# A change to a kernel

A Trainium2 kernel in Tile. Each change is traced through the code before it is run; then its result is given, and at the end why.

## The inputs

From the reference program:

~~~python
D_MODEL = 1024
BATCH = 1
SEQ = 1024
DEPTH = 1
D_MIX = D_MODEL
POOL_WINDOWS = (2, 4, 8, 16)
POOL_GROUPS = len(POOL_WINDOWS)
POOL_CH = 64
POOL_WIDTH = POOL_GROUPS * POOL_CH
MAX_WIN = max(POOL_WINDOWS)
HGRN_WIDTH = D_MIX - POOL_WIDTH
HGRN_HEAD_DIM = 128
HGRN_HEADS = HGRN_WIDTH // HGRN_HEAD_DIM
CHUNK = 64
D_FF = 4 * D_MODEL
RMS_EPS = 1e-5
IN_WIDTH = POOL_WIDTH + 4 * HGRN_WIDTH
GRID_W = 64
NA_HEADS = 8
NA_HEAD_DIM = 64
D_ATTN = NA_HEADS * NA_HEAD_DIM
NA_KH = 8
NA_KW = 16
Q_BLOCK_W = 16
K_BLOCK_W = 2 * NA_KW
N_COL_BLOCKS = GRID_W // Q_BLOCK_W
CONV_CH = 512
CONV_K = 31
D_FF_2 = 2816
FFN_CONV_K = 3
D_IN = 3 * D_ATTN + 2 * CONV_CH + 2 * D_MODEL
EPS = 1e-6
NEG = -1e30
_drawn_inputs = setup_inputs
def setup_inputs(seed=0):
    out = dict(first_inputs(seed))
    for name, value in second_inputs(seed + 1).items():
        if name != "x":
            out[name + "_2"] = value
    return out
def setup_inputs(seed=0):
    import zlib
    import numpy as np
    out = dict(_drawn_inputs(seed))
    spreads = {}
    factors = {'b_in_2': 7.935,
     'rpb_2': 7.892,
     'conv_dw_b_2': 8.0,
     'conv_ln_b_2': 21.567,
     'ffn_dw_b_2': 7.827,
     'conv_ln_g_2': 2.672}
    for name, (base, spread) in spreads.items():
        noise = np.random.default_rng([zlib.crc32(name.encode()), seed]).standard_normal(out[name].shape)
        drawn = base * np.exp(spread * noise) if base else spread * noise
        out[name] = __import__('jax').numpy.asarray(drawn.astype(out[name].dtype))
    for name, factor in factors.items():
        out[name] = (out[name] * factor).astype(out[name].dtype)
    return out
~~~

## The kernel

This version passes the check below. Parts that the changes do not touch are left out, as marked.

~~~python
from contextlib import ExitStack, contextmanager
import numpy as np
import concourse.bass as bass
import concourse.tile as tile
from concourse import mybir
F32 = mybir.dt.float32
F32R = mybir.dt.float32r
BF16 = mybir.dt.bfloat16
U8 = mybir.dt.uint8
AF = mybir.ActivationFunctionType
ALU = mybir.AluOpType
AX = mybir.AxisListType
P = 128
T = 1024
HN = 512
D = 1024
EPS1 = 1e-5
EPS2 = 1e-6
POOL_W = (2, 4, 8, 16)
LEVELS = (64, 32, 16, 8, 4, 2)
VECS = [
    ("g_mix", 8), ("lb", 6), ("g_hgrn", 6), ("pool_s", 2), ("g_mlp", 8), ("g_fin", 8),
# ... lines 23 to 26 left out
VOFF = {}
# ... lines 28 to 31 left out
NV = _o
HP_EVAC, HP_PREP, CONV_LATE = 300, 400, 1000
CH = ((0, 512), (512, 768), (768, 1024))
FB = dict(f=3, q=3, g=3)
ORDER = ("f0+q0 p0 v0 f1 g0 a00 c00 b00 a01 c01 b01 q1 a10 c10 g1 b10 a11 c11 f2 b11 v1 q2 g2 a20 c20 b20 f3 a21 c21 b21 q3 g3 "
         "a30 c30 b30 v2 a31 c31 f4 q4 g4 b31 a40 c40 b40 f5 q5 a41 c41 g5 b41 a50 c50 b50 a51 c51 p1 b51")
SQ = 1
KS = (2, 3, 4, 5, 0, 1, 6, 7)
CN = (5, 6, 8, 9)
OUTS = (((0, 1), (2, 3), (4, 5), (6, 7)), ((0, 1, 2, 3), (4, 5, 6, 7)), ((0, 1), (2, 3), (4, 5), (6, 7)))
ORD = (0, 1, 1, 1, 2, 2, 2, 2)
WA = 3
EA = "vvvvvvgg"
MA = (2, 2)
PA = (2, 2, 1)
SKEW = 2
SB = 4
FILL = (("cb0", "ca0", "q1", "k1"), ("cb1", "ca1", "q2", "k2"), ("cb2", "ca2", "q3", "k3"), ("cb3", "ca3"))
PG = (4, 6, 3, 3)
PAIRED = (0, 4, 1, 5, 2, 6, 3, 7)
LEAD, TRAIL = 2, 2
LEAD2 = 2
class Body:
    def __init__(self, ctx, tc, A):
        self.ctx, self.tc, self.nc, self.A = ctx, tc, tc.nc, A
        self.n = 0
        self.build()
    def nm(self, s="t"):
        self.n += 1
        return f"{s}_{self.n}"
    def pool(self, name, **kw):
        kw.setdefault("bufs", 1)
        if kw.get("space") != bass.MemoryType.DRAM:
            kw.setdefault("reuse_waits", "tile")
        return self.tc.tile_pool(name=name, **kw)
    def half(self, pool, tag, bufs=None, dt=F32):
        return pool.tile([P, HN], dt, tag=tag, name=self.nm(tag), **({} if bufs is None else dict(bufs=bufs)))
    def vec(self, name, i=0, n=1):
        return self.vecs[:, VOFF[name] + i:VOFF[name] + i + n]
    @contextmanager
    def psum(self, g, m=None, tag="m"):
        self.pmt = tag
        self.pmb = m or 8 - g
        with self.pool("pg", bufs=g, space=bass.MemoryType.PSUM) as self.pg, \
                self.pool("pm", bufs=8 - g, space=bass.MemoryType.PSUM) as self.pm:
            yield
    def eng(self, i):
        return self.nc.vector if EA[i] == "v" else self.nc.gpsimd
    def w_seq(self, seq):
        self.seq, self.wpos, self.wready = seq, 0, []
    def w_prep(self):
        nc = self.nc
        i = self.wpos + len(self.wready)
        with self.tc.high_priority(offset=HP_PREP):
            self.w_prep_(i)
    def w_prep_(self, i):
        nc = self.nc
        key, src = self.seq[i]
        if key[0] == "st":
            return self.st_prep(key, *src)
        raw = self.wp.tile([P, D], F32, tag="wraw", name=self.nm("wraw"), bufs=2)
        if key == ("p", 0):
            hi, lo = (self.xp.tile([P, D], F32R, tag=n, name=self.nm(n)) for n in ("whx", "wlx"))
        elif key[:2] == ("dn2", 5):
            hi, lo = self.big(self.H0, F32R, "whi"), self.big(self.H0, F32R, "wlo")
        else:
            hi = self.wp.tile([P, D], F32R, tag="whi", name=self.nm("whi"), bufs=2)
            lo = self.wp.tile([P, D], F32R, tag="wlo", name=self.nm("wlo"), bufs=2)
        nc.sync.dma_start(out=raw, in_=src)
        nc.scalar.activation(out=hi, in_=raw, func=AF.Copy)
        nc.vector.tensor_tensor(out=lo, in0=raw, in1=hi.bitcast(F32), op=ALU.subtract)
        self.wready.append((key, hi, lo))
    def st_prep(self, key, a1, a2):
        nc, ws = self.nc, self.ws
        tt = lambda o, a, b, op: nc.vector.tensor_tensor(out=o, in0=a, in1=b, op=op)
        raw = self.wp.tile([P, D], F32, tag="wraw", name=self.nm("wraw"), bufs=2)
        hi = self.wp.tile([P, D], F32R, tag="whi", name=self.nm("whi"), bufs=2)
        lo = self.wp.tile([P, D], F32R, tag="wlo", name=self.nm("wlo"), bufs=2)
        nu, ns, summed = self.wsb
        U = ws.tile([P, 2, HN], F32, tag="U", name=self.nm("U"), bufs=nu)
        A = ws.tile([P, HN], F32, tag="A", name=self.nm("A"), bufs=nu)
        V = ws.tile([P, 2, HN], F32, tag="V", name=self.nm("V"), bufs=1)
        nc.sync.dma_start(out=raw, in_=a1)
        nc.sync.dma_start(out=U[:, 1, :], in_=a2[:, 0:HN])
        nc.sync.dma_start(out=A, in_=a2[:, HN:D])
        if summed:
            nc.scalar.activation(out=hi, in_=raw, func=AF.Copy)
            nc.scalar.activation(out=lo, in_=hi.bitcast(F32), func=AF.Copy, scale=-1.0)
            nc.gpsimd.dma_start(out=lo, in_=a1, accum_op=ALU.add)
        else:
            nc.scalar.activation(out=hi, in_=raw, func=AF.Copy)
            tt(lo, raw, hi.bitcast(F32), ALU.subtract)
        tt(U[:, 0, :], U[:, 1, :], A, ALU.add)
        tt(V, U, raw[:, 0:HN].rearrange("p (o m) -> p o m", o=1).to_broadcast([P, 2, HN]), ALU.subtract)
        W = dict(A11=(hi[:, 0:HN], lo[:, 0:HN]), A12=(hi[:, HN:D], lo[:, HN:D]))
        for n, a in (("S2", V[:, 0, :]), ("S1", U[:, 0, :]), ("S3", V[:, 1, :]), ("A22", A), ("S4", V[:, 0, :])):
            if n == "S4":
                tt(a, raw[:, HN:D], a, ALU.subtract)
            sh = ws.tile([P, HN], F32R, tag="sh", name=self.nm("sh"), bufs=ns)
            sl = ws.tile([P, HN], F32R, tag="sl", name=self.nm("sl"), bufs=ns)
            nc.scalar.activation(out=sh, in_=a, func=AF.Copy)
            tt(sl, a, sh.bitcast(F32), ALU.subtract)
            W[n] = (sh, sl)
        W = {n: tuple(t.rearrange("p (k m) -> p k m", k=4) for t in w) for n, w in W.items()}
        self.wready.append((key, W, None))
    def factors(self, j, xr, g, pool, TA, TB):
        nc = self.nc
# ... lines 139 to 141 left out
        a, b = slice(0, HN), slice(HN, T)
        sub = lambda o, p, q: nc.vector.tensor_tensor(out=o, in0=p, in1=q, op=ALU.subtract)
        sub(y[:, b], x[:, b], y[:, b])
        sub(x[:, b], x[:, b], x[:, a])
        sub(x[:, a], x[:, a], y[:, b])
        sub(y[:, a], y[:, a], x[:, a])
        self.split(pool, x, dst=TA[j])
        self.split(pool, y, dst=TB[j])
    def right(self, h, TA, TB):
        half = lambda ts, c: [tuple(t[:, c * HN:c * HN + HN] for t in tt) for tt in ts]
        return dict(B11=half(h[:4], 0), B21=half(h[4:], 0), B22=half(h[4:], 1),
                    T2=half(TA, 0), T1=half(TA, 1), T4=half(TB, 0), T3=half(TB, 1))
    def strassen(self, keys, R, ends, tail):
        nc = self.nc
        def prod(p, w, x, first):
            for k in range(4):
                (wh, wl), (xh, xl) = w, x[k]
                for j, (a, b) in enumerate(((wh, xh), (wh, xl), (wl, xh))):
                    nc.tensor.matmul(out=p, lhsT=a[:, k, :], rhs=b, start=first and k == 0 and j == 0,
                                     stop=k == 3 and j == 2, skip_group_check=True)
        def keep(p):
            t = self.wa.tile([P, HN], F32, tag="abc", name=self.nm("abc"), bufs=self.wsb[1])
            with self.tc.high_priority(offset=HP_EVAC):
                nc.scalar.activation(out=t, in_=p, func=AF.Copy)
            return t
        def end(*a):
            with self.tc.high_priority(offset=HP_EVAC):
                ends(*a)
        bank = lambda: self.pg.tile([P, HN], F32, tag="g", name=self.nm("pg"))
        old = None
        for key in list(keys) + [None]:
            if key:
                W, _ = self.w_get(key)
                x, y, z = bank(), bank(), bank()
                prod(x, W["A11"], R["B11"], True)
                a = keep(x)
            else:
                tail()
            if old:
                k0, W0, x0, y0, b0, c0 = old
                prod(x0, W0["A22"], R["T4"], False)
                end(k0, 1, 0, x0, None)
            if key:
                prod(z, W["A12"], R["B21"], True)
                end(key, 0, 0, z, a)
            if old:
                prod(y0, W0["S4"], R["B22"], False)
                end(k0, 0, 1, y0, b0)
            if key:
                prod(x, W["S2"], R["T2"], False)
                b = keep(x)
                prod(y, W["S1"], R["T1"], True)
                prod(x, W["S3"], R["T3"], False)
                c = keep(x)
                end(key, 1, 1, y, c)
                old = (key, W, x, y, b, c)
    def w_get(self, key, ahead=1):
        while len(self.wready) < 1 + ahead and self.wpos + len(self.wready) < len(self.seq):
            self.w_prep()
        k, hi, lo = self.wready.pop(0)
        assert k == key, (k, key)
        self.wpos += 1
        return hi, lo
    def gemm(self, pairs, hs, p=None):
        nc = self.nc
        if p is None:
            p = self.pg.tile([P, HN], F32, tag="g", name=self.nm("pg"))
        n = len(pairs)
        for i, ((wh, wl), (xh, xl)) in enumerate(pairs):
            for j, (w, x) in enumerate(((wh, xh), (wh, xl), (wl, xh))):
                nc.tensor.matmul(out=p, lhsT=w, rhs=x[:, hs], start=(i == 0 and j == 0),
                                 stop=(i == n - 1 and j == 2))
        return p
    def held(self, key, X, evac, first, ahead):
        ps = []
        self.unit(key, X, lambda *a: ps.append(a), ahead=ahead)
        first()
        for a in ps:
            evac(*a)
    def unit(self, key, X, evac, order=None, tag="g", ahead=1):
        hi, lo = self.w_get(key, ahead)
        hi = hi.rearrange("p (k m) -> p k m", k=8)
        lo = lo.rearrange("p (k m) -> p k m", k=8)
        ks = order or range(8)
        for h in range(2):
            hs = slice(h * HN, h * HN + HN)
            p = None if tag == "g" else self.pm.tile([P, HN], F32, tag=tag, name=self.nm("pg"), bufs=MA[0])
            p = self.gemm([((hi[:, k, :], lo[:, k, :]), X[k]) for k in ks], hs, p)
            evac(h, hs, p)
    def pieces(self, key, X, evac, n):
        nc = self.nc
        hi, lo = (t.rearrange("p (k m) -> p k m", k=8) for t in self.w_get(key))
        done = 0
        for h in range(2):
            hs = slice(h * HN, h * HN + HN)
            p = self.pg.tile([P, HN], F32, tag="g", name=self.nm("pg"))
            for k in range(8):
                xh, xl = X[k]
                for j, (w, x) in enumerate(((hi, xh), (hi, xl), (lo, xh))):
                    nc.tensor.matmul(out=p, lhsT=w[:, k, :], rhs=x[:, hs], start=(k == 0 and j == 0), stop=(k == 7 and j == 2))
                    done += 1
                    if k == 7 and j == 2:
# ... lines 244 to 247 left out
    def big(self, pool, dt=F32, name="h"):
        return pool.tile([P, T], dt, tag="h", name=self.nm(name), bufs=16)
    def two_units(self, keys, X, evacs, order=range(8)):
        nc = self.nc
        w = [tuple(t.rearrange("p (k m) -> p k m", k=8) for t in self.w_get(key, ahead=1 - i)) for i, key in enumerate(keys)]
        ps = [[self.pg.tile([P, HN], F32, tag="g", name=self.nm("pg")) for h in range(2)] for _ in keys]
# ... lines 254 to 262 left out
        for u in range(2):
            for h in range(2):
                with self.tc.high_priority(offset=HP_EVAC):
                    evacs[u](h, slice(h * HN, h * HN + HN), ps[u][h])
    def split(self, pool, src, g=None, dst=None, eng=None):
        nc = self.nc
        hi, lo = dst or (self.big(pool, F32R, "hi"), self.big(pool, F32R, "lo"))
        if g is None:
            nc.scalar.activation(out=hi, in_=src, func=AF.Copy)
            (eng or nc.vector).tensor_tensor(out=lo, in0=src, in1=hi.bitcast(F32), op=ALU.subtract)
        else:
            self.last_hi = nc.scalar.activation(out=hi, in_=src, func=AF.Copy, scale=g)
            nc.vector.scalar_tensor_tensor(out=lo, in0=src, scalar=g, in1=hi.bitcast(F32),
                                           op0=ALU.mult, op1=ALU.subtract)
        return hi, lo
    def newton_rstd(self, pool, out, ss, shape, scale, eps, tag):
# ... lines 279 to 282 left out
        else:
            v = pool.tile(shape, F32, tag=tag + "v", name=self.nm("rv"))
            t = pool.tile(shape, F32, tag=tag + "t", name=self.nm("rt"))
# ... lines 286 to 291 left out
        nc.vector.tensor_tensor(out=out, in0=out, in1=t, op=ALU.mult)
    def sumsq(self, pool, acc, src, first, scale=None, eng=None):
        nc = self.nc
        eng = eng or nc.gpsimd
        if first:
            nc.scalar.activation(out=acc, in_=src, func=AF.Square, **({} if scale is None else dict(scale=scale)))
        else:
            q = pool("sq")
            nc.scalar.activation(out=q, in_=src, func=AF.Square, **({} if scale is None else dict(scale=scale)))
            eng.tensor_tensor(out=acc, in0=acc, in1=q, op=ALU.add)
    def bcast_sum(self, acc, h):
        p = self.pm.tile([P, HN], F32, tag=self.pmt, name=self.nm("pss"), bufs=self.pmb)
        self.nc.tensor.matmul(out=p, lhsT=self.ones, rhs=acc[:, h * HN:h * HN + HN], start=True, stop=True)
        return p
    def build(self):
        ctx, tc, nc, A = self.ctx, self.tc, self.nc, self.A
        E = ctx.enter_context
        self.cp = E(self.pool("cp"))
        self.wp = E(self.pool("wp"))
        self.H0 = E(self.pool("H0"))
        cp = self.cp
        nc.scalar.preload_act_table_set("natural_log_exp_and_others")
        self.vecs = cp.tile([P, NV], F32, tag="vecs", name="vecs")
        with tc.high_priority(offset=4 * HP_PREP):
            nc.sync.dma_start(out=self.vecs, in_=A["vecs"])
        self.ident = cp.tile([P, P], F32, tag="ident", name="ident")
        self.ones = cp.tile([P, P], F32, tag="ones", name="ones")
        nc.vector.memset(self.ones, 1.0)
        self.w_seq(self.sequence())
        x1 = E(self.tc.tile_pool(name="dr", bufs=1, space=bass.MemoryType.DRAM))
        self.xbd = x1.tile([8, P, T], F32, tag="xb", name="xbd")
        self.rfd = x1.tile([P, T], F32, tag="rf", name="rfd")
        self.yd = x1.tile([4, P, T], F32, tag="yd", name="yd")
        self.vd = x1.tile([T, 512], F32, tag="vd", name="vd")
        self.xd = [x1.tile([P, T], F32, tag=f"xd{m}", name=f"xd{m}") for m in range(8)]
        self.x2d = [x1.tile([P, T], F32, tag=f"xe{m}", name=f"xe{m}") for m in range(8)]
        self.ad2 = [x1.tile([P, T], F32, tag=f"ae{m}", name=f"ae{m}") for m in range(22)]
        self.ad = [x1.tile([P, T], F32, tag=f"ad{m}", name=f"ad{m}") for m in range(32)]
        with self.psum(PG[0], MA[1]):
            self.block1_mixer()
        self.H1 = E(self.pool("H1"))
# ... lines 333 to 335 left out
    def sequence(self):
        A = self.A
        seq = []
# ... lines 339 to 350 left out
        W = A["w_in2"]
# ... lines 352 to 360 left out
        up2 = lambda r: [(("up2", j), A["w_up2"][j]) for i in r for j in (i, 22 + i)]
# ... lines 362 to 368 left out
    def merge_order(n):
        g = lambda *ms: [("gate", m) for m in ms]
        w = lambda *ms: [("out", m) for m in ms]
        if n == "ga":
            return g(0, 1, 2, 3) + w(0, 1) + g(4, 5) + w(2) + g(6, 7) + w(3)
        return g(0, 1) + w(0) + g(2, 3) + w(1) + g(4, 5) + w(2) + g(6, 7) + w(3)
    G2 = [(0, 2), (2, 6), (6, 10), (10, 14), (14, 18), (18, 22)]
    def block1_mixer(self):
        tc, nc, A = self.tc, self.nc, self.A
        with ExitStack() as ctx:
            E = ctx.enter_context
            ap = E(self.pool("ap"))
            self.ap = ap
            self.mask = cp_mask = ap.tile([P, 8, P], U8, tag="mask", name="mask")
            self.seg = ap.tile([P, HN], F32, tag="seg", name="seg")
            self.PTs = []
            for i in range(2):
                t = ap.tile([P, HN], F32, tag=f"PT{i}", name=f"PT{i}")
# ... lines 387 to 389 left out
            X = []
            self.rB = self.cp.tile([P, T], F32, tag="rB", name="rB1")
            self.rT = ap.tile([P, 8], F32, tag="rT", name="rT1")
            with self.pool("xp") as xp:
                acc = xp.tile([P, T], F32, tag="acc", name="acc")
# ... lines 395 to 397 left out
                for k in range(8):
                    xt = xp.tile([P, T], F32, tag="xt", name=self.nm("xt"), bufs=8)
# ... lines 400 to 409 left out
                hm = xp.tile([P, 8, P], F32, tag="hm", name="hm")
                nc.sync.dma_start(out=hm, in_=A["hmask"])
                nc.gpsimd.tensor_copy(out=cp_mask, in_=hm)
                t4 = lambda n: xp.tile([P, T], F32, tag="sq", name=self.nm("sq"), bufs=3)
# ... lines 414 to 419 left out
                pt = self.pm.tile([P, HN], F32, tag="m", name="ptok", bufs=self.pmb)
# ... lines 421 to 424 left out
            lbt = cp_lb = ap.tile([P, 4, 6], F32, tag="lbt", name="lbt")
# ... lines 426 to 459 left out
    def hgrn_v(self, p, X):
# ... lines 461 to 463 left out
        V = self.ap.tile([P, 2080], F32, tag="V", name=self.nm("V"), bufs=2)[:, 0:2048].rearrange("p (j v) -> p j v", j=8)
        for j in range(8):
            if j % 2 == 0:
                ps = self.pg.tile([P, 2, 256], F32, tag="g", name=self.nm("pv"))
# ... lines 468 to 477 left out
    def hgrn_evac(self, hd, kind):
        nc, tp = self.nc, self.tp
        def evac(h, hs, p):
            t = self.half(tp, kind, FB[kind])
            nc.vector.tensor_tensor(out=t, in0=p, in1=self.rB[:, hs], op=ALU.mult)
            self.st[(kind, hd, h)] = t
        return evac
    def hgrn_mix(self, hd, h):
# ... lines 486 to 490 left out
        tt = lambda e, o, a, b, op: e.tensor_tensor(out=o, in0=a, in1=b, op=op)
        SUB, ADD, MUL = ALU.subtract, ALU.add, ALU.mult
        def log_sigmoid(x, o, e):
            act(out=e, in_=x, func=AF.Abs)
            act(out=e, in_=e, func=AF.Exp, scale=-1.0)
            act(out=e, in_=e, func=AF.Ln, bias=1.0)
            dve.scalar_tensor_tensor(out=o, in0=x, scalar=0.0, in1=e, op0=ALU.min, op1=SUB)
# ... lines 498 to 526 left out
        eb = tp.tile([P, 4, 2], F32, tag="eb", name=self.nm("eb"), bufs=2)
        act(out=eb, in_=b4[:, :, :, 63], func=AF.Exp)
        et = tp.tile([P, 4], F32, tag="et", name=self.nm("et"), bufs=2)
        tt(dve, et, eb[:, :, 0], eb[:, :, 1], MUL)
        PT = self.PTs[self.pti]
        self.pti = 1 - self.pti
        PT3 = PT.rearrange("p (b t) -> p b t", b=4)
        def scores(lt, rt, lv, w=None):
            n = P if w is None else 64
            ps = self.pm.tile([P, 4, n], F32, tag="sc", name=self.nm("psc"), bufs=MA[0])
            for j in range(4):
                js = slice(j * P, j * P + P)
                r = rt[:, js] if w is None else rt[:, js].rearrange("p (n c s) -> p n c s", c=2, s=w)[:, :, 1, :]
                nc.tensor.matmul(out=ps[:, j, :], lhsT=lt[:, js], rhs=r, start=True, stop=True)
            o, m = PT3, self.mask[:, lv:lv + 1, :].to_broadcast([P, 4, P])
            if w is not None:
                o, m = (a.rearrange("p j (n c s) -> p j n c s", c=2, s=w)[:, :, :, 1, :] for a in (o, m))
                ps = ps.rearrange("p j (n s) -> p j n s", s=w)
            dve.copy_predicated(out=o, mask=m, data=ps)
        scores(kf, sq, 7)
        scores(kf, qf, 6, 1)
        kx = tp.tile([P, 4, 64], F32, tag="kx", name=self.nm("kx"), bufs=2)
        tt(dve, kx, b4[:, :, 0, 63:64].to_broadcast([P, 4, 64]), c4[:, :, 0, :], SUB)
        act(out=kx, in_=kx, func=AF.Exp)
        ps = self.pm.tile([P, 4, 64], F32, tag="sc", name=self.nm("psc"), bufs=MA[0])
# ... lines 552 to 573 left out
        pk = self.pm.tile([P, 4, P], F32, tag="m", name=self.nm("pk"), bufs=self.pmb)
        for j in range(4):
            nc.tensor.transpose(out=pk[:, j, :], in_=ke[:, j * P:j * P + P], identity=self.ident)
        kt = tp.tile([P, 4, P], F32, tag="kt", name=self.nm("kt"))
        act(out=kt, in_=pk, func=AF.Copy)
        yield
        V = self.V[hd // 2]
        vs = slice((hd % 2) * P, (hd % 2) * P + P)
        pd = self.pm.tile([P, 4, P], F32, tag="m", name=self.nm("pd"), bufs=self.pmb)
        for j in range(4):
            nc.tensor.matmul(out=pd[:, j, :], lhsT=kt[:, j, :], rhs=V[:, h * 4 + j, vs], start=True, stop=True)
        S = tp.tile([P, 4, P], F32, tag="S", name=self.nm("S"), bufs=2)
# ... lines 586 to 597 left out
        po = self.pm.tile([P, 4, P], F32, tag="m", name=self.nm("po"), bufs=self.pmb)
# ... lines 599 to 610 left out
        sqo = tp.tile([P, 4, P], F32, tag="on", name=self.nm("sqo"), bufs=2)
        act(out=sqo, in_=po, func=AF.Square)
        ss = tp.tile([P, 4], F32, tag="ss", name=self.nm("ss"), bufs=2)
        dve.tensor_reduce(out=ss, in_=sqo, axis=AX.X, op=ALU.add)
        rs = tp.tile([P, 4], F32, tag="rs", name=self.nm("rs"), bufs=2)
        self.newton_rstd(tp, rs, ss, [P, 4], 1.0 / P, EPS1, "nh")
        on = tp.tile([P, 4, P], F32, tag="on", name=self.nm("on"), bufs=2)
        dve.tensor_tensor(out=on, in0=po, in1=rs.rearrange("p (j o) -> p j o", o=1).to_broadcast([P, 4, P]), op=MUL)
        pt = self.pm.tile([P, 4, P], F32, tag="m", name=self.nm("pt"), bufs=self.pmb)
        for j in range(4):
            nc.tensor.transpose(out=pt[:, j, :], in_=on[:, j, :], identity=self.ident)
        if h == 0:
            self.Y[2 + hd] = self.ap.tile([P, T], F32, tag="y", name=self.nm("y"), bufs=4)
# ... lines 624 to 629 left out
    def pool_prep(self):
        nc, A = self.nc, self.A
        self.rc = self.ap.tile([P, 2, 16], F32, tag="rc", name="rc")
        nc.gpsimd.dma_start(out=self.rc, in_=A["rcnt"])
        self.bd = self.ap.tile([P, 2, P], F32, tag="bd", name="bd")
        nc.gpsimd.memset(self.bd, 0.0)
        for g in range(4):
            o = (g % 2) * 64
            nc.gpsimd.dma_start(out=self.bd[o:o + 64, g // 2, o:o + 64], in_=A["pool_w"][g])
    PAD = 16
    def pool_evac(self, i):
        PAD = self.PAD
        u = self.us[i] = self.ap.tile([P, 2080], F32, tag="V", name=self.nm("us"), bufs=2)
        self.nc.vector.memset(u[:, 0:PAD], 0.0)
        def evac(h, hs, p):
            self.nc.vector.tensor_tensor(out=u[:, PAD + h * HN:PAD + h * HN + HN], in0=p, in1=self.rB[:, hs], op=ALU.mult)
        return evac
    def pool_mix(self, i):
# ... lines 648 to 650 left out
        r = self.ap.tile([P, T], F32, tag="y", name=self.nm("y"), bufs=4)
        self.Y[i] = r
        wins = POOL_W[2 * i:2 * i + 2]
        add = lambda o, a, b: nc.vector.tensor_tensor(out=o, in0=a, in1=b, op=ALU.add)
        if i == 0:
            add(s[:, 1:], u[:, 1:], u[:, :-1])
# ... lines 657 to 666 left out
        for gg in range(2):
            ps_ = slice(gg * 64, gg * 64 + 64)
            nc.vector.scalar_tensor_tensor(out=m[ps_, 16:], in0=r[ps_, 16:], scalar=1.0 / wins[gg], in1=u[ps_, PAD + 16:],
                                           op0=ALU.mult, op1=ALU.subtract)
        nc.vector.tensor_tensor(out=m[:, 0:16], in0=r[:, 0:16], in1=rc[:, i, :], op=ALU.mult)
        nc.vector.tensor_tensor(out=m[:, 0:16], in0=m[:, 0:16], in1=u[:, PAD:PAD + 16], op=ALU.subtract)
        for h in range(2):
            hs = slice(h * HN, h * HN + HN)
            p = self.pm.tile([P, HN], F32, tag="m", name=self.nm("pp"), bufs=self.pmb)
            nc.tensor.matmul(out=p, lhsT=bd[:, i, :], rhs=m[:, hs], start=True, stop=True)
            nc.scalar.activation(out=r[:, hs], in_=p, func=AF.Copy, scale=self.vec("pool_s", i))
    def stats_rB(self, pool, acc, eps, out=None):
        if out is None:
            out = self.rB = self.cp.tile([P, T], F32, tag="rB", name=self.nm("rB"))
        for h in range(2):
            ps = self.bcast_sum(acc, h)
            self.newton_rstd(pool, out[:, h * HN:h * HN + HN], ps, [P, HN], 1.0 / D, eps, "nr")
    def down(self, keys, nk, nm, xr, act, after=None):
        nc = self.nc
        m = 0
        for key in keys:
            hi, lo = (t.rearrange("p (m k c) -> p m k c", m=nm, k=nk) for t in self.w_get(key))
            for i in range(nm):
                for h in range(2):
# ... lines 691 to 696 left out
    def block1_ffn(self):
        nc, A = self.nc, self.A
        H0, H1 = self.H0, self.H1
        with self.pool("o1") as o1:
            Y = [None] * 8
            ks = KS
            t4 = lambda n: o1.tile([P, T], F32, tag="t4", name=self.nm(n), bufs=4)
            for k in ks:
                y = self.Y[k]
                if 2 <= k < 6:
                    y = self.big(H0, F32, "yr")
                    nc.sync.dma_start(out=y, in_=self.yd[k - 2])
                Y[k] = self.split(H0, y)
            xr, h = [None] * 8, [None] * 8
            acc = t4("acc")
            def out1(m):
                xi = t4("xi")
                nc.sync.dma_start(out=xi, in_=A["xT"][m])
                x = xr[m] = o1.tile([P, T], F32, tag="xr", name=self.nm("xr"), bufs=8)
                def evac(hh, hs, p):
                    nc.vector.tensor_tensor(out=x[:, hs], in0=p, in1=xi[:, hs], op=ALU.add)
                return evac
            def after1(m):
                h[m] = self.split(H1, xr[m], self.vec("g_mlp", m))
                nc.scalar.dma_start(out=self.xd[m], in_=xr[m])
                self.sumsq(t4, acc, xr[m], m == 0)
# ... lines 723 to 727 left out
            def finish(i, r, hs):
                nc.scalar.activation(out=r, in_=r, func=AF.Square)
                nc.scalar.dma_start(out=self.ad[i][:, hs], in_=r)
            def up(i, t4, ahead=1, first=None):
                rr = t4("r")
                def evac(hh, hs, p):
                    r = rr[:, hs]
                    nc.vector.scalar_tensor_tensor(out=r, in0=p, scalar=0.0, in1=self.rB[:, hs], op0=ALU.max, op1=ALU.mult)
                    finish(i, r, hs)
                if first:
                    self.held(("up1", i), h, evac, first, ahead)
                else:
                    self.unit(("up1", i), h, evac, ahead=ahead)
            TA, TB = ([(self.big(H0, F32R, "th"), self.big(H0, F32R, "tl")) for _ in range(4)] for _ in range(2))
            for i in range(LEAD):
                up(i, t4, 1 if i < LEAD - 1 else 0, None if i else lambda: self.stats_rB(t4, acc, EPS1))
                for j in (0, 1, 2, 3) if i == 0 else ():
                    self.factors(j, xr, "g_mlp", H0, TA, TB)
        self.wsb = (2, 4, False)
        with self.pool("wa") as self.wa, self.pool("ws") as self.ws:
            R = self.right(h, TA, TB)
            def ends(key, i, c, p, a):
                hs = slice(c * HN, c * HN + HN)
                r = self.wa.tile([P, HN], F32, tag="r", name=self.nm("r"), bufs=4)
                src = p
                if a is not None:
                    nc.vector.tensor_tensor(out=r, in0=p, in1=a, op=ALU.add)
                    src = r
                nc.vector.scalar_tensor_tensor(out=r, in0=src, scalar=0.0, in1=self.rB[:, hs], op0=ALU.max, op1=ALU.mult)
                finish(key[1] + i, r, hs)
            def tail():
                up(32 - TRAIL, lambda n: self.big(H0, F32, n))
            self.strassen([("st", m) for m in range(LEAD, 32 - TRAIL, 2)], R, ends, tail)
        with self.pool("xr") as xp, self.pool("tb") as tb:
            t4 = lambda n: tb.tile([P, T], F32, tag="t4", name=self.nm(n), bufs=4)
            acts = {}
            def load(g):
                for i in range(4 * g, 4 * g + 4):
                    r = self.big(H1 if 0 < g < 7 else H0, F32, "r")
                    nc.sync.dma_start(out=r, in_=self.ad[i])
                    acts[i] = self.split(H0, r)
# ... lines 769 to 772 left out
            for m in range(8):
                xr.append(xp.tile([P, T], F32, tag="xr", name=self.nm("xr"), bufs=8))
                nc.sync.dma_start(out=xr[m], in_=self.xd[m])
            gg = self.cp.tile([P, 8], F32, tag="gg", name="gg")
            nc.vector.tensor_tensor(out=gg, in0=self.vec("g_fin", 0, 8), in1=self.vec("g_n1", 0, 8), op=ALU.mult)
            gs = self.cp.tile([P, 8], F32, tag="gs", name="gs")
            g2 = self.cp.tile([P, 8], F32, tag="g2", name="g2")
# ... lines 780 to 786 left out
            def after(m):
                self.sumsq(t4, acc1, xr[m], m == 0, gs[:, m:m + 1], eng=nc.vector)
                h1.append(self.split(H1, xr[m], gg[:, m:m + 1]))
                nc.gpsimd.dma_start(out=self.xbd[m], in_=xr[m])
                self.sumsq(t4, accf, xr[m], m == 0)
# ... lines 792 to 797 left out
            self.rT = self.cp.tile([P, 8], F32, tag="rT2", name="rT2")
            pt = self.pm.tile([P, HN], F32, tag="m", name="ptok2", bufs=self.pmb)
# ... lines 800 to 806 left out
    KBASE = (0, 8, 24, 32)
    KTYPE = (0, 1, 1, 2)
    def block2_mixer(self):
        nc, A = self.nc, self.A
        H0, H1, h1 = self.H0, self.H1, self.h1
# ... lines 812 to 835 left out
        with self.pool("c2") as c2:
# ... lines 837 to 839 left out
            with self.psum(6):
                TA, TB = ([(self.big(H1, F32R, "th"), self.big(H1, F32R, "tl")) for _ in range(4)] for _ in range(2))
# ... lines 842 to 847 left out
    def t4(self, n):
        return self.c2.tile([P, T], F32, tag="t4", name=self.nm(n), bufs=4)
    def merge(self, cs, attn):
        nc, A = self.nc, self.A
        H0, H1 = self.H0, self.H1
        mg = lambda n: self.c2.tile([P, T], F32, tag="mg", name=self.nm(n), bufs=8)
        M = [mg("mg") for _ in range(8)]
# ... lines 855 to 862 left out
                    def evac(h, hs, p):
                        nc.vector.tensor_tensor(out=t[:, hs], in0=p, in1=self.rB[:, hs], op=ALU.mult)
                        nc.scalar.activation(out=t[:, hs], in_=t[:, hs], func=AF.Sigmoid, bias=self.vec(b, m))
# ... lines 866 to 891 left out
        for m in PAIRED:
# ... lines 893 to 896 left out
            def evac(h, hs, p):
                nc.vector.tensor_tensor(out=x[:, hs], in0=p, in1=xi[:, hs], op=ALU.add)
# ... lines 899 to 901 left out
            self.sumsq(self.t4, acc, x, m == 0)
        self.stats2 = lambda: self.stats_rB(self.t4, acc, EPS2)
    def conv3(self, j, u, c):
        nc = self.nc
        w = lambda k: self.vec("fw", 3 * j + k)
        nc.scalar.activation(out=c, in_=u, func=AF.Identity, scale=w(1), bias=self.vec("fb", j))
        nc.vector.scalar_tensor_tensor(out=c[:, 1:], in0=u[:, :-1], scalar=w(0), in1=c[:, 1:], op0=ALU.mult, op1=ALU.add)
        nc.vector.scalar_tensor_tensor(out=c[:, :-1], in0=u[:, 1:], scalar=w(2), in1=c[:, :-1], op0=ALU.mult, op1=ALU.add)
        if j < 22:
            self.gelu = nc.scalar.activation(out=c, in_=c, func=AF.Gelu)
        return c
    def gated(self, i, cg, cv):
        nc = self.nc
        nc.vector.tensor_tensor(out=cv, in0=cv, in1=cg, op=ALU.mult)
        nc.gpsimd.dma_start(out=self.ad2[i], in_=cv)
    def up2(self, i, tile, ahead=1, first=None):
        nc = self.nc
        c = []
        for j in (i, 22 + i):
            u = tile("u")
            def evac(h, hs, p):
                nc.vector.tensor_tensor(out=u[:, hs], in0=p, in1=self.rB[:, hs], op=ALU.mult)
            if first and j < 22:
                self.held(("up2", j), self.h2, evac, first, 1)
            else:
                self.unit(("up2", j), self.h2, evac, ahead=1 if j < 22 else ahead)
            c.append(self.conv3(j, u, tile("c")))
            if j >= 22:
                self.gated(i, *c)
            yield
    def block2_ffn(self, TA, TB):
        nc, A = self.nc, self.A
        H0, H1 = self.H0, self.H1
        tag = lambda pool, t, n: lambda name: pool.tile([P, T], F32, tag=t, name=self.nm(name), bufs=n)
        self.wsb = (1, 3, True)
        with self.psum(6), self.pool("ws2") as self.ws, self.pool("wa2") as self.wa:
            u, c = tag(self.wa, "u", 3), tag(self.wa, "c", 2)
            us, cs = {}, {}
            def ends(key, r, h, p, a):
# ... lines 941 to 945 left out
                src = p
                if a is not None:
                    nc.vector.tensor_tensor(out=t[:, hs], in0=p, in1=a, op=ALU.add)
                    src = t[:, hs]
                nc.vector.tensor_tensor(out=t[:, hs], in0=src, in1=self.rB[:, hs], op=ALU.mult)
                if whole:
                    with self.tc.high_priority(offset=-HP_EVAC):
                        cs[k] = self.conv3(22 * r + i, us.pop(k), c("c"))
                        if (i, 1 - r) in cs:
                            self.gated(i, cs.pop((i, 0)), cs.pop((i, 1)))
            two = self.up2(21, lambda n: self.big(H1, F32, n))
            self.strassen([("st", i) for i in range(LEAD2, 21)], self.right(self.h2, TA, TB), ends, lambda: next(two))
            for _ in two:
                pass
        with self.pool("c3") as self.c2:
            self.down2()
    def down2(self):
        nc, A = self.nc, self.A
        H0, H1 = self.H0, self.H1
        acts = {}
        def load(g):
            for i in range(*self.G2[g]):
                r = self.big(H0 if g else H1, F32, "r")
                nc.sync.dma_start(out=r, in_=self.ad2[i])
                acts[i] = self.split(H1, r)
        xr = []
        load(0)
        for m in range(8):
            xr.append(self.c2.tile([P, T], F32, tag="mg", name=self.nm("xr"), bufs=8))
            nc.sync.dma_start(out=xr[m], in_=self.x2d[m])
        with self.psum(6):
            for g, (a, b) in enumerate(self.G2[:5]):
                load(g + 1)
                self.down([("dn2", g, i) for i in range(4 if g else 2)], b - a, 2 if g else 4, xr,
                          [acts.pop(k) for k in range(a, b)])
        with self.psum(3):
            self.last([acts.pop(k) for k in range(*self.G2[5])], xr)
    def last(self, act, xr):
        nc, A = self.nc, self.A
        H0, H1 = self.H0, self.H1
        w = [tuple(t.rearrange("p (m k c) -> p m k c", m=2, k=4) for t in self.w_get(("dn2", 5, i), ahead=min(WA, 3 - i))) for i in range(4)]
        acc = self.t4("accf")
        with self.tc.issue_after(self.gelu.ins):
            nc.scalar.preload_act_table_set("natural_log_exp_and_others")
        todo = []
        rb = [None] * len(CH)
        def count(c, q):
            t0, t1 = CH[c]
            n = (t1 - t0) // P
            rb[c] = ps = self.pm.tile([P, HN], F32, tag="m", name=self.nm("pss"), bufs=self.pmb)[:, 0:n]
            for j in range(n):
                for e, a in enumerate((acc[:, t0:t1], q)):
                    nc.tensor.matmul(out=ps[:, j:j + 1], lhsT=a[:, j * P:j * P + P], rhs=self.ones[:, 0:1],
                                     start=e == 0, stop=e == 1)
        def stats(c):
            t0, t1 = CH[c]
            n = (t1 - t0) // P
            r = self.c2.tile([P, n], F32, tag="rt", name=self.nm("rt"), bufs=2)
            self.newton_rstd(self.c2, r, rb[c], [P, n], 1.0 / D, EPS2, "nf")
            rb[c] = self.pm.tile([P, HN], F32, tag="m", name=self.nm("prb"), bufs=self.pmb)[:, 0:t1 - t0]
            for j in range(n):
                nc.tensor.matmul(out=rb[c][:, j * P:j * P + P], lhsT=r[:, j:j + 1].to_broadcast([P, P]), rhs=self.ident,
                                 start=True, stop=True)
        def out(c, ms):
            t0, t1 = CH[c]
            o = self.big(H0, F32, "o").rearrange("p (m t) -> p m t", t=t1 - t0)[:, 0:len(ms), :]
            for i, m in enumerate(ms):
                nc.vector.scalar_tensor_tensor(out=o[:, i, :], in0=xr[m][:, t0:t1], scalar=self.vec("g_f", m), in1=rb[c],
                                               op0=ALU.mult, op1=ALU.mult)
            nc.sync.dma_start(out=A["outT"][ms[0]:ms[-1] + 1, :, t0:t1].rearrange("m p t -> p m t"), in_=o)
        for c, (t0, t1) in enumerate(CH):
            hs, n = slice(t0, t1), t1 - t0
            add = nc.vector if c == len(CH) - 1 else nc.gpsimd
            for m in range(8):
                hi, lo = w[m // 2]
                x = xr[m][:, hs]
                p = self.pg.tile([P, HN], F32, tag="g", name=self.nm("pg"))[:, 0:n]
# ... lines 1023 to 1050 left out
    def conv_gate(self, i, sg):
        nc, c1 = self.nc, self.cp1
        def evac(h, hs, p):
            t = self.half(c1, "ct", 3)
            nc.vector.tensor_tensor(out=t, in0=p, in1=self.rB[:, hs], op=ALU.mult)
            nc.scalar.activation(out=t, in_=t, func=AF.Sigmoid, bias=self.vec("b_cb", i))
            sg[h] = t
        return evac
    def conv_val(self, i, sg, u):
        nc = self.nc
        def evac(h, hs, p):
            nc.vector.tensor_tensor(out=u[:, hs], in0=p, in1=self.rB[:, hs], op=ALU.mult)
            nc.vector.scalar_tensor_tensor(out=u[:, hs], in0=u[:, hs], scalar=self.vec("b_ca", i), in1=sg[h],
                                           op0=ALU.add, op1=ALU.mult)
        return evac
    def conv31(self, i, u):
        nc = self.nc
        c = self.big(self.H0, F32, "cv")
        w = lambda k: self.vec("cw", i * 31 + k)
        nc.vector.tensor_scalar(out=c, in0=u, scalar1=w(15), scalar2=self.vec("cb", i), op0=ALU.mult, op1=ALU.add)
        for k in (15 + s * d for d in range(1, 16) for s in (1, -1)):
            d = k - 15
            o = slice(max(0, -d), T - max(0, d))
            s = slice(max(0, d), T - max(0, -d))
            nc.vector.scalar_tensor_tensor(out=c[:, o], in0=u[:, s], scalar=w(k), in1=c[:, o], op0=ALU.mult, op1=ALU.add)
        return c
    def conv_norm(self, cs):
        nc = self.nc
        big = lambda n: self.big(self.H0, F32, n)
# ... lines 1080 to 1104 left out
    def v2(self):
        nc, c1 = self.nc, self.cp1
        for vp in range(2):
            w = [tuple(t.rearrange("p (k m) -> p k m", k=4) for t in self.w_get(("v2", 2 * vp + i), ahead=2 - i)) for i in range(2)]
            def part(ps, j, ks):
                js = slice(j * P, j * P + P)
                for k in ks:
                    wh, wl = w[k // 4]
                    xh, xl = self.h1[k]
                    for e, (x, ww) in enumerate(((xh, wh), (xh, wl), (xl, wh))):
                        nc.tensor.matmul(out=ps[:, j % 2, :], lhsT=x[:, js], rhs=ww[:, k % 4, :],
                                         start=(k + e + j % 2 == 0), stop=(j % 2 == 1 and k == 7 and e == 2))
            for js in ((0, 1, 2, 3, 4, 5), (6, 7)) if vp == 0 else ((0, 1), (2, 3), (4, 5), (6, 7)):
                ps = [self.pg.tile([P, 2, 256], F32, tag="g", name=self.nm("pv")) for _ in js[::2]]
# ... lines 1119 to 1129 left out
        def evac(h, hs, p):
            t = self.half(c1, "qt", 2)
            nc.vector.tensor_tensor(out=t, in0=p, in1=self.rB[:, hs], op=ALU.mult)
            nc.vector.tensor_scalar(out=t, in0=t, scalar1=self.vec(b, i), scalar2=f, op0=ALU.add, op1=ALU.mult)
            th, tl = hi[:, hs], lo[:, hs]
            if n == "q2":
                th, tl = (a.rearrange("p (n r c) -> p r n c", n=4, r=8) for a in (th, tl))
                t = t.rearrange("p (r n c) -> p r n c", n=4, r=8)
            nc.scalar.activation(out=th, in_=t, func=AF.Copy)
            nc.vector.tensor_tensor(out=tl, in0=t, in1=th.bitcast(F32), op=ALU.subtract)
        return (n, i), self.h1, evac
    def att_items(self, i, h, qk, V, o):
# ... lines 1142 to 1146 left out
        sm = c1.tile([P, 8], F32, tag="sm", name=self.nm("sm"), bufs=2)
        def finish():
            rec = c1.tile([P, 8], F32, tag="rec", name=self.nm("rec"), bufs=2)
            nc.vector.reciprocal(out=rec, in_=sm)
            on = c1.tile([P, 4, 2, 64], F32, tag="on", name=self.nm("on"))
            nc.vector.tensor_tensor(out=on, in0=po[0].rearrange("p n (d f) -> p n d f", d=2),
                                    in1=rec.rearrange("p (n d o) -> p n d o", d=2, o=1).to_broadcast([P, 4, 2, 64]), op=ALU.mult)
            pt = self.pm.tile([P, 4, P], F32, tag="pp", name=self.nm("pto"), bufs=PA[1])
            for n in range(4):
                nc.tensor.transpose(out=pt[:, n, :], in_=on[:, n].rearrange("p d f -> p (d f)"), identity=self.ident)
            nc.scalar.activation(out=grid(o, 8 * h, 8, 0, 64).rearrange("p r (n c) -> p n r c", n=4),
                                 in_=pt.rearrange("p n (r c) -> p n r c", c=16), func=AF.Identity, bias=self.vec("b_v", i))
        for it in range(8):
# ... lines 1160 to 1162 left out
            if (hd, ty) not in bias:
                bt = c1.tile([P, 384], F32, tag="bt", name=self.nm("bt"), bufs=6)
                nc.sync.dma_start(out=bt, in_=self.A["bias"][2 * i + hd, 3 * h + ty])
                bias[(hd, ty)] = bt
            if hd == 0:
                kb = self.KBASE[n]
                psc2 = [self.pm.tile([P, 384], F32, tag="sc", name=self.nm("psc"), bufs=PA[0]) for _ in range(2)]
# ... lines 1170 to 1175 left out
            s = c1.tile([P, 384], F32, tag="s", name=self.nm("s"), bufs=SB)
            mx = c1.tile([P, 1], F32, tag="mx", name=self.nm("mx"), bufs=4)
# ... lines 1178 to 1180 left out
            def second(n=n, s=s, ps_=ps_, it=it):
                if it == 0:
                    po.append(self.pm.tile([P, 4, P], F32, tag="po", name=self.nm("pao"), bufs=PA[2]))
                ppt = self.pm.tile([P, 3, P], F32, tag="pp", name=self.nm("ppt"), bufs=PA[1])
                for kt in range(3):
                    nc.tensor.transpose(out=ppt[:, kt, :], in_=s[:, kt * P:kt * P + P], identity=self.ident)
                pT = c1.tile([P, 3, P], F32, tag="pT", name=self.nm("pT"), bufs=2)
                nc.scalar.activation(out=pT, in_=ppt, func=AF.Copy)
                for kt in range(3):
                    nc.tensor.matmul(out=po[0][:, n, ps_], lhsT=pT[:, kt, :], rhs=V[h + kt][:, n, ps_], start=(kt == 0), stop=(kt == 2))
# ... lines 1191 to 1195 left out
    def attention(self, i, q, k, out):
        nc, c1, A = self.nc, self.cp1, self.A
        V = []
        for rg in range(4):
            v = c1.tile([P, 4, P], F32, tag="V2", name=self.nm("V2"), bufs=5)
# ... lines 1201 to 1214 left out
def f32(a):
    return np.ascontiguousarray(np.asarray(a, dtype=np.float32))
def tiles_km(w, mt):
    K, M = w.shape
    return np.ascontiguousarray(w.reshape(K // P, P, M // mt, mt).transpose(2, 1, 0, 3)).reshape(M // mt, P, -1)
def pack_down(w, nm):
    K, M = w.shape
    t = w.reshape(K // P, P, M // (P * nm), nm, P).transpose(2, 1, 3, 0, 4)
    return np.ascontiguousarray(t).reshape(M // (P * nm), P, -1)
def place_bias(rpb):
    R = np.full((8, 2, 3, 8, 16, 12, 32), -1e30, np.float32)
# ... lines 1226 to 1240 left out
def lay_out(I):
    R = {}
# ... lines 1243 to 1276 left out
def constants():
    C = {}
# ... lines 1279 to 1293 left out
def kernel(**inputs):
# ... lines 1295 to 1299 left out
    A = {n: nc.dram_tensor(n, a.shape, F32, kind="ExternalInput").ap() for n, a in arrays.items()}
    A["outT"] = nc.dram_tensor("outT", (8, P, T), F32, kind="ExternalOutput").ap()
# ... lines 1302 to 1307 left out
~~~

## The check

Each version is built for the chip and then run in the instruction-level simulator with its race detector on. The run must end, and the outputs must be finite and agree with the reference within bounds. A version can fail by a data race, a semaphore race, a deadlock, NaN or inf, wrong values, a read of memory that it has not written, or a refusal by the build. The simulator fills memory that was never written with NaN and refuses most reads of bytes that still belong to an earlier tile. Tile gives a tile its slot at its first write; tiles of one tag take their slots in the order in which the code first writes them, while other ready work may be reordered; a deadlock over slots is found when the kernel is built. The race detector takes semaphore waits and drains, with what follows from them, as order. Queue order serves between TensorE's matmuls and transposes, except in the row-tile case below; on another engine it does not order a compute instruction's write after an earlier compute instruction's read, whatever the distance. It also counts as data races, when nothing orders them, two engines on one PSUM bank and 32-partition quadrant, reads included; two matmuls from different row tiles of one tiling mode into one bank and quadrant; and two Pool instructions in which different Q7 cores both read or both write the same 16 partitions, the cores being counted from each operand's start partition. A wait on an engine's compute instruction covers its earlier compute instructions. Most reads of SBUF or PSUM bytes last written under another tensor's name are refused, padding included.

## Change 1, to the kernel above

~~~diff
--- before.py
+++ after.py
@@ -50,6 +50,7 @@
 PG = (4, 6, 3, 3)
 PAIRED = (0, 4, 1, 5, 2, 6, 3, 7)
 LEAD, TRAIL = 2, 2
+HP_OUT = 300
 LEAD2 = 2
 class Body:
     def __init__(self, ctx, tc, A):
@@ -104,6 +105,7 @@
     def st_prep(self, key, a1, a2):
         nc, ws = self.nc, self.ws
         tt = lambda o, a, b, op: nc.vector.tensor_tensor(out=o, in0=a, in1=b, op=op)
+        first = self.seq[self.wpos + len(self.wready) - 1][0][0] != "st"
         raw = self.wp.tile([P, D], F32, tag="wraw", name=self.nm("wraw"), bufs=2)
         hi = self.wp.tile([P, D], F32R, tag="whi", name=self.nm("whi"), bufs=2)
         lo = self.wp.tile([P, D], F32R, tag="wlo", name=self.nm("wlo"), bufs=2)
@@ -111,9 +113,9 @@
         U = ws.tile([P, 2, HN], F32, tag="U", name=self.nm("U"), bufs=nu)
         A = ws.tile([P, HN], F32, tag="A", name=self.nm("A"), bufs=nu)
         V = ws.tile([P, 2, HN], F32, tag="V", name=self.nm("V"), bufs=1)
-        nc.sync.dma_start(out=raw, in_=a1)
-        nc.sync.dma_start(out=U[:, 1, :], in_=a2[:, 0:HN])
-        nc.sync.dma_start(out=A, in_=a2[:, HN:D])
+        loads = [(raw, a1), (U[:, 1, :], a2[:, 0:HN]), (A, a2[:, HN:D])]
+        for o, a in loads[1:] + loads[:1] if first else loads:
+            nc.sync.dma_start(out=o, in_=a)
         if summed:
             nc.scalar.activation(out=hi, in_=raw, func=AF.Copy)
             nc.scalar.activation(out=lo, in_=hi.bitcast(F32), func=AF.Copy, scale=-1.0)
@@ -126,7 +128,7 @@
         W = dict(A11=(hi[:, 0:HN], lo[:, 0:HN]), A12=(hi[:, HN:D], lo[:, HN:D]))
         for n, a in (("S2", V[:, 0, :]), ("S1", U[:, 0, :]), ("S3", V[:, 1, :]), ("A22", A), ("S4", V[:, 0, :])):
             if n == "S4":
-                tt(a, raw[:, HN:D], a, ALU.subtract)
+                self.st_made = tt(a, raw[:, HN:D], a, ALU.subtract).ins
             sh = ws.tile([P, HN], F32R, tag="sh", name=self.nm("sh"), bufs=ns)
             sl = ws.tile([P, HN], F32R, tag="sl", name=self.nm("sl"), bufs=ns)
             nc.scalar.activation(out=sh, in_=a, func=AF.Copy)
@@ -171,7 +173,8 @@
         old = None
         for key in list(keys) + [None]:
             if key:
-                W, _ = self.w_get(key)
+                W, _ = self.w_get(key, ahead=1 if old else 0)
+                made = self.st_made
                 x, y, z = bank(), bank(), bank()
                 prod(x, W["A11"], R["B11"], True)
                 a = keep(x)
@@ -183,7 +186,10 @@
                 end(k0, 1, 0, x0, None)
             if key:
                 prod(z, W["A12"], R["B21"], True)
-                end(key, 0, 0, z, a)
+                with ExitStack() as e:
+                    if not old:
+                        e.enter_context(self.tc.issue_after(made))
+                    end(key, 0, 0, z, a)
             if old:
                 prod(y0, W0["S4"], R["B22"], False)
                 end(k0, 0, 1, y0, b0)
@@ -703,10 +709,11 @@
             t4 = lambda n: o1.tile([P, T], F32, tag="t4", name=self.nm(n), bufs=4)
             for k in ks:
                 y = self.Y[k]
-                if 2 <= k < 6:
-                    y = self.big(H0, F32, "yr")
-                    nc.sync.dma_start(out=y, in_=self.yd[k - 2])
-                Y[k] = self.split(H0, y)
+                with self.tc.high_priority(offset=HP_OUT if k < 6 and k != 1 else 0):
+                    if 2 <= k < 6:
+                        y = self.big(H0, F32, "yr")
+                        nc.sync.dma_start(out=y, in_=self.yd[k - 2])
+                    Y[k] = self.split(H0, y)
             xr, h = [None] * 8, [None] * 8
             acc = t4("acc")
             def out1(m):
@@ -953,7 +960,7 @@
                         cs[k] = self.conv3(22 * r + i, us.pop(k), c("c"))
                         if (i, 1 - r) in cs:
                             self.gated(i, cs.pop((i, 0)), cs.pop((i, 1)))
-            two = self.up2(21, lambda n: self.big(H1, F32, n))
+            two = self.up2(21, lambda n: u(n) if n == "u" else self.big(H1, F32, n))
             self.strassen([("st", i) for i in range(LEAD2, 21)], self.right(self.h2, TA, TB), ends, lambda: next(two))
             for _ in two:
                 pass
~~~

### Trace

1. Hunks in order.
 - `HP_OUT = 300`: a new constant.
 - `st_prep`: `first` reads `self.seq` at one index.
 - `st_prep`: the three loads into `raw`, `U[:, 1, :]` and `A` may be reordered (tags `wraw`, `U`, `A`).
 - `st_prep`: `self.st_made` keeps the DVE instruction that forms S4 in `V[:, 0, :]`.
 - `strassen`: the first `w_get` has `ahead=0`, and `made` is saved (tags `wraw`, `whi`, `wlo`, `U`, `A`, `V`, `sh`, `sl`).
 - `strassen`: the first `end(key, 0, 0, z, a)` is traced inside `issue_after(made)` (bank `z`, tag `abc`).
 - `block1_ffn`: the `yr` loads and Y splits get a priority (H0, tag `h`).
 - `block2_ffn`: `up2(21)` takes `u` from `self.wa` (tag `u`, 3 slots) in place of H1.

2. `HP_OUT` has one user, the `high_priority` call. For k = 1, 6, 7 the offset is 0. The code already passes `offset=-HP_EVAC`, so the sign of an offset is not restricted to positive; zero adds nothing.

3. `first` in `st_prep`. `w_prep` computes `i = self.wpos + len(self.wready)` and nothing is appended before `st_prep` runs, so the index is i - 1, the preceding sequence entry. In block 1, `up(1)` runs with `ahead` 0: `up(0)` prepared `("up1", 1)`, the pop empties `wready`, and `wpos` then points at the first `st` key. The previous key is thus not `st`, and `first` is true there; for the next keys it is false. The lines of `sequence` are left out, but a wrong value of `first` would alter load order only.

4. Load order. Does any consumer run before `raw` arrives? `activation(out=hi, in_=raw)` and `tt(V, U, raw...)` read it, and both are traced after all three loads. The three tiles have different tags, so no tag's first-write order changes, and Tile makes the waits from traced accesses. For `summed`, the accumulate into `lo` reads `a1` from DRAM and follows the ACT write of `lo`, untouched.

5. `self.st_made`. `tt` is a lambda that returns what `nc.vector.tensor_tensor` returns, and `.ins` on an engine call's result is the form in `self.gelu.ins`. Is `st_made` set before `made = self.st_made`? With `ahead=0` and an empty `wready`, the loop `len(self.wready) < 1` runs `w_prep` once, hence `st_prep` once, which assigns it. In block 2 the mixer lines that call `up2` are partly left out; an `st` prepared there would write into `self.ws`, a pool not open there, so `st` preparation belongs to `strassen`. `made` is then the first key's own S4.

6. Lookahead by hand, block 1, keys 2, 4, ..., 28. Trip 1: `old` is None, st2 prepared and popped. Trip 2: `ahead=1`, `wready` empty, so st4 and st6 are prepared and st4 popped. Trip 3: `wready` = [st6], st8 is prepared. Middle trips prepare one each. Last trip (28): the entry after it is prepared, as formerly. The key order is unchanged, so `assert k == key` holds.
 Per tag, first writes still go st2, st4, st6. In trip 2, st6's `hi` is the third in two `whi` slots: it needs st2's `hi`, whose last read is the A12 product of trip 1. That product is traced already and depends on nothing of st6.

7. Slots of `sh`/`sl`. Block 1 has 4 for 5 sums: S4 waits for S2's release by `prod(x, W["S2"], ...)`. Block 2 has 3: A22 waits for S2, S4 for S1. S2's product needs `keep(x)`, which needs neither A22 nor S4. In trip 2 the next key's S1 waits on the old A22, released by `prod(x0, W0["A22"], ...)`, which follows only the new key's A11 product. No cycle arises from the later preparation.

8. The `issue_after` edge. Could `end(key, 0, 0)` wait on `made` while `made` waits on that end? `made` reads `raw[:, HN:D]` and rewrites `V[:, 0, :]`, so it needs the loads, the V subtraction, and the S2 reads of V into `sh` and `sl`. If the tracking held V whole, S3's reads count too: S2, S1, S3 fill three slots, which even ns = 3 supplies with no product done.
 The made instruction therefore needs no bank, no `abc` tile and no output of `end`. Regions of `ws` reused from earlier pools wait on uses traced earlier. The edge points from later to earlier work on one engine. `finish` issues on ACT and its DMA queue, so takes no edge. In block 2, lines 941 to 945 of `ends` are left out, but everything in `ends` for (0, 0) is traced after `made`.

9. Does holding z's release stall PE in a loop? `z` is one of the key's three banks; PE next writes x and y, the other two. The fourth bank request comes in trip 2, after `end` could run. That stays acyclic because `made` does not depend on later matmuls.

10. Y splits. KS is (2, 3, 4, 5, 0, 1, 6, 7), so 2, 3, 4, 5, 0 get 300 and 1, 6, 7 get 0. Tag `h` of H0: four `yr` and sixteen hi/lo make 20 first writes in 16 slots, in code order regardless of priority. Through k = 5 there are 12 writes, each `yr` released by its own split. A promoted load cannot run before its `yd` write, since that is a traced DRAM dependency, nor before the X tiles leave H0, whose readers do not read the splits. Raising priority alters choice among ready instructions only; the waits that the data needs come from traced accesses.

11. Tag `u` in block 2. The lines that allot `t` in `ends` are left out; `us.pop(k)` and `tag(self.wa, "u", 3)` show one tile per (i, r). Key 20 makes (20, 0) at `end(key, 0, 0)` and (20, 1) at `end(key, 1, 1)`. Then `tail()` runs up2's first half, taking a third `u` before the key-20 tiles are finished. Is a third slot free? Tiles (19, 1) and (19, 0) were completed by `end(k0, 1, 0)` and `end(k0, 0, 1)` in trip 20 and read by their `conv3`, all traced before the tail. Those convs need two `c` slots, freed by `gated`; no step there waits on the tail. So 2 + 1 = 3 fits.

12. What follows: the tail's unit takes two banks while x0, y0 stay held, within 6. `conv3(21, u, c)` writes an H1 tile. H1 holds TA and TB; `T2` and `T1` are the TA halves, last read in key 20's own products, before the tail, so a slot comes free. The remaining ends finish (20, 1) and (20, 0); then `for _ in two` asks for a fourth `u`, for j = 43, and the conv of 21 or of key 20 frees one. A tail tile that had waited on key 20 would have locked PE, because `prod(x0, W0["A22"], ...)` is traced after it; the count rules that out.

13. Shape and content: `u(n)` is [P, T] F32 like `big`; evac writes both halves before `conv3` reads. H1 need falls by two, and tag `u` does not grow. Both uses end inside the `with` that owns `wa2`. The `self.gelu` trace order is the same.

14. Weighing. The riskiest new access is the tail's `u` tile among three slots; it closes because `us.pop(k)` with `conv3` for key 19 precedes `tail()` in the trace and does not depend on it. Next is the `issue_after` edge, closed by S4 needing only loads and early sums. No racing access, unwritten read or illegal operand was found. Forecast: the version should pass, the residual risk being a slot cycle in left-out lines.

Verdict before the run: it passes the check (chance of passing: 87 in 100).

### Result

The version passed the check. It also gave the right result on a Trainium2 chip.

## Why change 1 passed

A near version deadlocked:

~~~text
DeadlockException: Deadlock detected!
Tile c_3001_18105 (needed by I-18106, InstActivation from kernel.py::914) is waiting for a slot of tag 'c' of pool 'wa2' (bufs=2); all of that tag's slots are held by c_2999_18069, c_3000_18087.
Tile whi_3047_18313 (needed by I-18316, InstActivation from kernel.py::102) is waiting for a slot of tag 'whi' of pool 'wp' (bufs=2); all of that tag's slots are held by whi_3004_18114, whi_3036_18243.
Tile wraw_3076_18468 (needed by I-18471, InstDMACopy from kernel.py::101) is waiting for a slot of tag 'wraw' of pool 'wp' (bufs=2); all of that tag's slots are held by wraw_3046_18312, wraw_3069_18406.
[cut]
~~~

From that version to this one:

~~~diff
--- before.py
+++ after.py
@@ -961,5 +961,5 @@
                         if (i, 1 - r) in cs:
                             self.gated(i, cs.pop((i, 0)), cs.pop((i, 1)))
-            two = self.up2(21, lambda n: (u if n == "u" else c)(n))
+            two = self.up2(21, lambda n: u(n) if n == "u" else self.big(H1, F32, n))
             self.strassen([("st", i) for i in range(LEAD2, 21)], self.right(self.h2, TA, TB), ends, lambda: next(two))
             for _ in two:
~~~

The easiest place to break is the last trip of block 2, where `tail()` runs the first half of `up2(21)` before key 20 is finished. Tag `c` has two slots (`tag(self.wa, "c", 2)`), and a key needs both: `self.gated(i, cs.pop((i, 0)), cs.pop((i, 1)))` runs only when both conv outputs exist, and only that frees them.

In the near version `(u if n == "u" else c)(n)` put the tail's conv output in `c` too. It is kept in `c.append(...)` across the `yield`, until j = 43 after `strassen` ends. The order of first writes is then the tail, (20, 1), (20, 0). The message fits: `c_3001_18105` waits while `c_2999_18069` and `c_3000_18087` hold both slots. The names 2999, 3000 and 3001 are consecutive, and in the printed code only the last trip makes three `c` tiles with no other name between them: the tail, (20, 1) and (20, 0). So (20, 0) waits; the tail's tile cannot go before j = 43, and that of (20, 1) not before (20, 0) is made. The `whi` and `wraw` waits are likely downstream.

Here `self.big(H1, F32, n)` keeps the tail's output out of `c`. Its H1 slot comes from TA, read last by key 20's S2 and S1 products, before the tail. Of the tags of `wa2` only `u` is shared: three slots, with two held by key 20 and one for the tail.

The rule, that a tile waits for a slot of its own tag, comes from the message and the stated check.

The trace in hindsight. Steps 11 and 12 decided it: the `u` count of 2 + 1 = 3 is right, and so is the H1 slot freed by TA.

Step 12 has one false sentence: a tail tile waiting on key 20 "would have locked PE". The tail's two banks plus x0 and y0 make 4 of 6, and `prod(x0, W0["A22"], R["T4"], False)` needs no tail output, so PE could go on (not run).

Step 14 ranks the `u` tile as riskiest. The near run shows the tighter count in `c`, where key 20's pair already fills both slots; no step states that the tail's held output would have been a third.

Step 7 says without limit that the next key's S1 waits on the old A22. That holds for block 2's three slots; with block 1's four it is the next key's S3 that does, and the absence of a cycle is unchanged.

Steps 5 and 11 inferred left-out callers and the allotment of `t`. The pass settles the `issue_after` and slot-cycle doubts for this build.

To carry over. When a change moves a tile between pools around a deferred generator half, count the tiles of each tag that stay live across the `yield`, including pairs that are released only together.
